# Per-block stream count for the modulation vectors: accumulation on the vector engine, column turn on the tensor engine, and the derived scale and gate columns

A Trainium2 kernel in raw Bass, reviewed for correctness before it was run.

## The reference

~~~python
import jax, jax.numpy as jnp
from jax import lax
import numpy as np
D_MODEL = 1024
BATCH = 1
SEQ = 512
DEPTH = 2
GRID_W = 64
CTX_LEN = 256
HEAD_DIM = 64
ROPE_BASE = 10000.0
EPS = 1e-6
NEG = -1e30
A_Q_HEADS = D_MODEL // (2 * HEAD_DIM)
A_KV_HEADS = 2
WINDOW = 128
BLOCK = 128
B_DV = 128
B_DK = 64
B_HEADS = D_MODEL // (2 * B_DV)
GATE_RANK = 16
GATE_TAU = 16.0
GLA_CHUNK = 64
C_HEADS = D_MODEL // HEAD_DIM
NA_ROWS = 8
NA_COLS = 16
NA_QCOLS = 16
NA_KCOLS = 32
D_FF = -(-8 * D_MODEL // (3 * 256)) * 256
A_Q = A_Q_HEADS * HEAD_DIM
A_KV = A_KV_HEADS * HEAD_DIM
B_QK = B_HEADS * B_DK
B_V = B_HEADS * B_DV
AB_SIZES = (A_Q, A_KV, A_KV, B_QK, B_QK, B_V, B_V, GATE_RANK, GATE_RANK)
AB_SPLITS = [int(s) for s in np.cumsum(AB_SIZES)[:-1]]
AB_IN = int(sum(AB_SIZES))
AB_OUT = A_Q + B_V
N_EVEN = (DEPTH + 1) // 2
N_ODD = DEPTH // 2
kernel_name = "hybrid_window_gla_natten_dit_block"
def rms_norm(x, g):
    xf = x.astype(jnp.float32)
    y = xf * lax.rsqrt(jnp.mean(xf * xf, axis=-1, keepdims=True) + EPS)
    return (y * g.astype(jnp.float32)).astype(x.dtype)
def to_heads(t, n):
    b, s, _ = t.shape
    return t.reshape(b, s, n, -1).transpose(0, 2, 1, 3)
def from_heads(t):
    b, n, s, d = t.shape
    return t.transpose(0, 2, 1, 3).reshape(b, s, n * d)
def axial_angles(T):
    nf = HEAD_DIM // 4
    inv = ROPE_BASE ** (-jnp.arange(nf, dtype=jnp.float32) / nf)
    t = jnp.arange(T)
    row = (t // GRID_W).astype(jnp.float32)
    col = (t % GRID_W).astype(jnp.float32)
    return row[:, None] * inv[None, :], col[:, None] * inv[None, :]
def rope_2d(t, ang_r, ang_c):
    half = t.shape[-1] // 2
    def rot(u, ang):
        u1, u2 = jnp.split(u, 2, axis=-1)
        cos = jnp.cos(ang).astype(u.dtype)
        sin = jnp.sin(ang).astype(u.dtype)
        return jnp.concatenate([u1 * cos - u2 * sin, u2 * cos + u1 * sin], axis=-1)
    return jnp.concatenate([rot(t[..., :half], ang_r), rot(t[..., half:], ang_c)], axis=-1)
def window_attention(q, k, v, qc, kc, vc, sink, need_ctx):
    b, hq, T, dh = q.shape
    hkv = k.shape[1]
    g = hq // hkv
    nb = T // BLOCK
    scale = dh ** -0.5
    qb = q.reshape(b, hkv, g, nb, BLOCK, dh)
    def band(t):
        tp = jnp.pad(t, ((0, 0), (0, 0), (BLOCK, BLOCK), (0, 0))).reshape(b, hkv, nb + 2, BLOCK, dh)
        return jnp.concatenate([tp[:, :, :-2], tp[:, :, 1:-1], tp[:, :, 2:]], axis=3)
    kb, vb = band(k), band(v)
    s_loc = jnp.einsum('bhgnqd,bhnkd->bhgnqk', qb, kb).astype(jnp.float32) * scale
    qpos = jnp.arange(nb)[:, None] * BLOCK + jnp.arange(BLOCK)[None, :]
    kpos = (jnp.arange(nb)[:, None] - 1) * BLOCK + jnp.arange(3 * BLOCK)[None, :]
    valid = ((jnp.abs(qpos[:, :, None] - kpos[:, None, :]) <= WINDOW)
             & (kpos >= 0)[:, None, :] & (kpos < T)[:, None, :])
    s_loc = jnp.where(valid, s_loc, NEG)
    s_ctx = jnp.einsum('bhgnqd,bhld->bhgnql', qb, kc).astype(jnp.float32) * scale
    sink_f = sink.astype(jnp.float32).reshape(1, hkv, g, 1, 1, 1)
    sink_l = jnp.broadcast_to(sink_f, s_loc.shape[:-1] + (1,))
    p = jax.nn.softmax(jnp.concatenate([s_loc, s_ctx, sink_l], axis=-1), axis=-1)
    nk = 3 * BLOCK
    L = kc.shape[2]
    o = (jnp.einsum('bhgnqk,bhnkd->bhgnqd', p[..., :nk].astype(v.dtype), vb)
         + jnp.einsum('bhgnql,bhld->bhgnqd', p[..., nk:nk + L].astype(v.dtype), vc))
    o = o.reshape(b, hq, T, dh)
    oc = None
    if need_ctx:
        qcb = qc.reshape(b, hkv, g, L, dh)
        sc = jnp.einsum('bhgqd,bhkd->bhgqk', qcb, kc).astype(jnp.float32) * scale
        sink_c = jnp.broadcast_to(sink.astype(jnp.float32).reshape(1, hkv, g, 1, 1), sc.shape[:-1] + (1,))
        pc = jax.nn.softmax(jnp.concatenate([sc, sink_c], axis=-1), axis=-1)
        oc = jnp.einsum('bhgqk,bhkd->bhgqd', pc[..., :L].astype(vc.dtype), vc).reshape(b, hq, L, dh)
    return o, oc
def gla_chunked(q, k, v, log_a, s0):
    b, h, T, dk = q.shape
    dv = v.shape[-1]
    n = T // GLA_CHUNK
    r = lambda t: t.reshape(b, h, n, GLA_CHUNK, t.shape[-1])
    q, k, v, la = r(q), r(k), r(v), r(log_a)
    cum = jnp.cumsum(la, axis=3)
    cum_last = cum[:, :, :, -1:, :]
    qg = q * jnp.exp(cum)
    kg = k * jnp.exp(-cum)
    kd = k * jnp.exp(cum_last - cum)
    causal = jnp.tril(jnp.ones((GLA_CHUNK, GLA_CHUNK), dtype=bool))
    att = jnp.where(causal, jnp.einsum('bhncd,bhnsd->bhncs', qg, kg), 0.0)
    o = jnp.einsum('bhncs,bhnsv->bhncv', att, v)
    ds = jnp.einsum('bhncd,bhncv->bhndv', kd, v)
    decay = jnp.exp(cum_last[:, :, :, 0, :])
    def step(s, inp):
        dcy, d = inp
        return dcy[..., None] * s + d, s
    s_fin, s_in = lax.scan(step, s0, (jnp.moveaxis(decay, 2, 0), jnp.moveaxis(ds, 2, 0)))
    s_in = jnp.moveaxis(s_in, 0, 2)
    o = o + jnp.einsum('bhncd,bhndv->bhncv', qg, s_in)
    return o.reshape(b, h, T, dv), s_fin
def gla_final_state(k, v, log_a):
    cum = jnp.cumsum(log_a, axis=2)
    kd = k * jnp.exp(cum[:, :, -1:, :] - cum)
    return jnp.einsum('bhtd,bhtv->bhdv', kd, v)
def bidir_gla(q, k, v, lf, lb, qc, kc, vc, lfc, lbc, need_ctx):
    flip = lambda t: t[:, :, ::-1]
    b, h, _, dk = q.shape
    dv = v.shape[-1]
    oc = None
    if need_ctx:
        zero = jnp.zeros((b, h, dk, dv), jnp.float32)
        oc_f, sc_f = gla_chunked(qc, kc, vc, lfc, zero)
        oc_b, sc_b = gla_chunked(flip(qc), flip(kc), flip(vc), flip(lbc), zero)
        oc = oc_f + flip(oc_b)
    else:
        sc_f = gla_final_state(kc, vc, lfc)
        sc_b = gla_final_state(flip(kc), flip(vc), flip(lbc))
    o_f, _ = gla_chunked(q, k, v, lf, sc_f)
    o_b, _ = gla_chunked(flip(q), flip(k), flip(v), flip(lb), sc_b)
    return o_f + flip(o_b), oc
def parallel_window_gla(hl, hc, w_in, w_out, sink, gf_w, gf_b, gb_w, gb_b, norm_g, ang_r, ang_c, need_ctx):
    def project(h):
        aq, ak, av, bq, bk, bv, bo, rf, rb = jnp.split(h @ w_in, AB_SPLITS, axis=-1)
        log_f = jax.nn.log_sigmoid((rf @ gf_w + gf_b).astype(jnp.float32)) / GATE_TAU
        log_b = jax.nn.log_sigmoid((rb @ gb_w + gb_b).astype(jnp.float32)) / GATE_TAU
        a = (to_heads(aq, A_Q_HEADS), to_heads(ak, A_KV_HEADS), to_heads(av, A_KV_HEADS))
        g = (to_heads(bq, B_HEADS).astype(jnp.float32) * B_DK ** -0.5,
             to_heads(bk, B_HEADS).astype(jnp.float32),
             to_heads(bv, B_HEADS).astype(jnp.float32),
             to_heads(log_f, B_HEADS), to_heads(log_b, B_HEADS))
        return a, g, bo
    (aq, ak, av), (bq, bk, bv, lf, lb), bo = project(hl)
    (aqc, akc, avc), (bqc, bkc, bvc, lfc, lbc), boc = project(hc)
    aq = rope_2d(aq, ang_r, ang_c)
    ak = rope_2d(ak, ang_r, ang_c)
    oa, oac = window_attention(aq, ak, av, aqc, akc, avc, sink, need_ctx)
    ob, obc = bidir_gla(bq, bk, bv, lf, lb, bqc, bkc, bvc, lfc, lbc, need_ctx)
    def gla_out(o, og):
        o = o * lax.rsqrt(jnp.mean(o * o, axis=-1, keepdims=True) + EPS)
        o = o * norm_g.astype(jnp.float32).reshape(B_HEADS, 1, B_DV)
        return from_heads(o).astype(og.dtype) * jax.nn.silu(og)
    yl = jnp.concatenate([from_heads(oa), gla_out(ob, bo)], axis=-1) @ w_out
    yc = None
    if need_ctx:
        yc = jnp.concatenate([from_heads(oac), gla_out(obc, boc)], axis=-1) @ w_out
    return yl, yc
def neighbourhood_attention(q, k, v, kc, vc, rel_bias):
    b, h, T, dh = q.shape
    rows = T // GRID_W
    kh = min(NA_ROWS, rows)
    scale = dh ** -0.5
    n_seg = GRID_W // NA_QCOLS
    kg = k.reshape(b, h, rows, GRID_W, dh)
    vg = v.reshape(b, h, rows, GRID_W, dh)
    qcol = np.arange(GRID_W).reshape(n_seg, NA_QCOLS)
    cs = np.clip(qcol - NA_COLS // 2, 0, GRID_W - NA_COLS)
    seg_start = np.clip(np.arange(n_seg) * NA_QCOLS - NA_COLS // 2, 0, GRID_W - NA_KCOLS)
    keycol = seg_start[:, None] + np.arange(NA_KCOLS)[None, :]
    col_ok = (keycol[:, None, :] >= cs[:, :, None]) & (keycol[:, None, :] < cs[:, :, None] + NA_COLS)
    col_off = np.clip(keycol[:, None, :] - qcol[:, :, None] + NA_COLS - 1, 0, 2 * NA_COLS - 2)
    bias_cols = rel_bias.astype(jnp.float32)[:, :, col_off]
    col_ok = jnp.asarray(col_ok)[:, :, None, :]
    def row_block(args):
        r, q_row = args
        rs = jnp.clip(r - kh // 2, 0, rows - kh)
        k_seg = lax.dynamic_slice_in_dim(kg, rs, kh, axis=2)[:, :, :, keycol]
        v_seg = lax.dynamic_slice_in_dim(vg, rs, kh, axis=2)[:, :, :, keycol]
        q_seg = q_row.reshape(b, h, n_seg, NA_QCOLS, dh)
        s = jnp.einsum('bhjqd,bhrjkd->bhjqrk', q_seg, k_seg).astype(jnp.float32) * scale
        row_off = rs + jnp.arange(kh) - r + NA_ROWS - 1
        bias = bias_cols[:, row_off].transpose(0, 2, 3, 1, 4)
        s = jnp.where(col_ok, s + bias[None], NEG)
        s_loc = s.reshape(b, h, n_seg, NA_QCOLS, kh * NA_KCOLS)
        s_ctx = jnp.einsum('bhjqd,bhld->bhjql', q_seg, kc).astype(jnp.float32) * scale
        p = jax.nn.softmax(jnp.concatenate([s_loc, s_ctx], axis=-1), axis=-1)
        nloc = kh * NA_KCOLS
        p_loc = p[..., :nloc].reshape(b, h, n_seg, NA_QCOLS, kh, NA_KCOLS).astype(v.dtype)
        o = (jnp.einsum('bhjqrk,bhrjkd->bhjqd', p_loc, v_seg)
             + jnp.einsum('bhjql,bhld->bhjqd', p[..., nloc:].astype(vc.dtype), vc))
        return o.reshape(b, h, GRID_W, dh)
    q_rows = jnp.moveaxis(q.reshape(b, h, rows, GRID_W, dh), 2, 0)
    out = lax.map(row_block, (jnp.arange(rows), q_rows))
    return jnp.moveaxis(out, 0, 2).reshape(b, h, T, dh)
def neighbourhood_mixer(hl, hc, w_in, w_out, rel_bias, need_ctx):
    q, k, v = [to_heads(t, C_HEADS) for t in jnp.split(hl @ w_in, 3, axis=-1)]
    qc, kc, vc = [to_heads(t, C_HEADS) for t in jnp.split(hc @ w_in, 3, axis=-1)]
    yl = from_heads(neighbourhood_attention(q, k, v, kc, vc, rel_bias)) @ w_out
    yc = None
    if need_ctx:
        sc = jnp.einsum('bhqd,bhkd->bhqk', qc, kc).astype(jnp.float32) * HEAD_DIM ** -0.5
        pc = jax.nn.softmax(sc, axis=-1).astype(vc.dtype)
        yc = from_heads(jnp.einsum('bhqk,bhkd->bhqd', pc, vc)) @ w_out
    return yl, yc
def swiglu(h, w_in, w_out):
    g, u = jnp.split(h @ w_in, 2, axis=-1)
    return (jax.nn.silu(g) * u) @ w_out
def setup_inputs(seed: int = 0) -> dict:
    key = jax.random.key(seed)
    ks = jax.random.split(key, 24)
    f32 = jnp.float32
    nrm = lambda k, shape, fan_in: jax.random.normal(k, shape, f32) * fan_in ** -0.5
    gain = lambda k, shape: 1.0 + 0.02 * jax.random.normal(k, shape, f32)
    return {
        "x": jax.random.normal(ks[0], (BATCH, SEQ, D_MODEL), f32),
        "c": jax.random.normal(ks[1], (BATCH, D_MODEL), f32),
        "ctx": jax.random.normal(ks[2], (BATCH, CTX_LEN, D_MODEL), f32),
        "c_ctx": jax.random.normal(ks[3], (D_MODEL,), f32),
        "w_mod": 0.5 * nrm(ks[4], (DEPTH, D_MODEL, 6 * D_MODEL), D_MODEL),
        "b_mod": 0.02 * jax.random.normal(ks[5], (DEPTH, 6 * D_MODEL), f32),
        "g_mix_pre": gain(ks[6], (DEPTH, D_MODEL)),
        "g_mix_post": gain(ks[7], (DEPTH, D_MODEL)),
        "g_ffn_pre": gain(ks[8], (DEPTH, D_MODEL)),
        "g_ffn_post": gain(ks[9], (DEPTH, D_MODEL)),
        "w_ffn_in": nrm(ks[10], (DEPTH, D_MODEL, 2 * D_FF), D_MODEL),
        "w_ffn_out": nrm(ks[11], (DEPTH, D_FF, D_MODEL), D_FF),
        "ab_w_in": nrm(ks[12], (N_EVEN, D_MODEL, AB_IN), D_MODEL),
        "ab_w_out": nrm(ks[13], (N_EVEN, AB_OUT, D_MODEL), AB_OUT),
        "a_sink": jax.random.normal(ks[14], (N_EVEN, A_Q_HEADS), f32),
        "gla_gate_f_w": nrm(ks[15], (N_EVEN, GATE_RANK, B_QK), GATE_RANK),
        "gla_gate_f_b": 0.1 * jax.random.normal(ks[16], (N_EVEN, B_QK), f32),
        "gla_gate_b_w": nrm(ks[17], (N_EVEN, GATE_RANK, B_QK), GATE_RANK),
        "gla_gate_b_b": 0.1 * jax.random.normal(ks[18], (N_EVEN, B_QK), f32),
        "gla_norm_g": gain(ks[19], (N_EVEN, B_V)),
        "na_w_in": nrm(ks[20], (N_ODD, D_MODEL, 3 * D_MODEL), D_MODEL),
        "na_w_out": nrm(ks[21], (N_ODD, D_MODEL, D_MODEL), D_MODEL),
        "na_rel_bias": 0.1 * jax.random.normal(ks[22], (N_ODD, C_HEADS, 2 * NA_ROWS - 1, 2 * NA_COLS - 1), f32),
    }
def reference(x, c, ctx, c_ctx, w_mod, b_mod, g_mix_pre, g_mix_post, g_ffn_pre, g_ffn_post,
              w_ffn_in, w_ffn_out, ab_w_in, ab_w_out, a_sink, gla_gate_f_w, gla_gate_f_b,
              gla_gate_b_w, gla_gate_b_b, gla_norm_g, na_w_in, na_w_out, na_rel_bias):
    T = x.shape[1]
    ang_r, ang_c = axial_angles(T)
    xl, xc = x, ctx
    for i in range(DEPTH):
        need_ctx = i < DEPTH - 1
        ml = (jax.nn.silu(c) @ w_mod[i] + b_mod[i])[:, None, :]
        mc = jax.nn.silu(c_ctx) @ w_mod[i] + b_mod[i]
        sh1, sc1, gt1, sh2, sc2, gt2 = jnp.split(ml, 6, axis=-1)
        csh1, csc1, cgt1, csh2, csc2, cgt2 = jnp.split(mc, 6, axis=-1)
        hl = rms_norm(xl, g_mix_pre[i]) * (1.0 + sc1) + sh1
        hc = rms_norm(xc, g_mix_pre[i]) * (1.0 + csc1) + csh1
        if i % 2 == 0:
            j = i // 2
            yl, yc = parallel_window_gla(hl, hc, ab_w_in[j], ab_w_out[j], a_sink[j],
                                         gla_gate_f_w[j], gla_gate_f_b[j], gla_gate_b_w[j], gla_gate_b_b[j],
                                         gla_norm_g[j], ang_r, ang_c, need_ctx)
        else:
            j = i // 2
            yl, yc = neighbourhood_mixer(hl, hc, na_w_in[j], na_w_out[j], na_rel_bias[j], need_ctx)
        xl = xl + gt1 * rms_norm(yl, g_mix_post[i])
        fl = swiglu(rms_norm(xl, g_ffn_pre[i]) * (1.0 + sc2) + sh2, w_ffn_in[i], w_ffn_out[i])
        xl = xl + gt2 * rms_norm(fl, g_ffn_post[i])
        if need_ctx:
            xc = xc + cgt1 * rms_norm(yc, g_mix_post[i])
            fc = swiglu(rms_norm(xc, g_ffn_pre[i]) * (1.0 + csc2) + csh2, w_ffn_in[i], w_ffn_out[i])
            xc = xc + cgt2 * rms_norm(fc, g_ffn_post[i])
    return xl
_drawn_inputs = setup_inputs
def setup_inputs(seed=0):
    import zlib
    import numpy as np
    out = dict(_drawn_inputs(seed))
    spreads = {}
    factors = {'g_mix_pre': 4.401,
     'g_mix_post': 7.03,
     'g_ffn_pre': 5.18,
     'g_ffn_post': 7.042,
     'a_sink': 64.0,
     'gla_gate_f_b': 5.285,
     'gla_gate_b_b': 6.475,
     'gla_norm_g': 8.0,
     'na_rel_bias': 8.0}
    for name, (base, spread) in spreads.items():
        noise = np.random.default_rng([zlib.crc32(name.encode()), seed]).standard_normal(out[name].shape)
        drawn = base * np.exp(spread * noise) if base else spread * noise
        out[name] = __import__('jax').numpy.asarray(drawn.astype(out[name].dtype))
    for name, factor in factors.items():
        out[name] = (out[name] * factor).astype(out[name].dtype)
    return out
~~~

## The kernel before

This version passed the check below.

Parts that the change does not touch are left out, as marked.

~~~python
from contextlib import ExitStack
import numpy as np
import concourse.bass as bass
from concourse import mybir
F32, F32R, BF16 = mybir.dt.float32, mybir.dt.float32r, mybir.dt.bfloat16
ALU, ACT = mybir.AluOpType, mybir.ActivationFunctionType
AX = mybir.AxisListType.X
P = 128
D = 1024
KT = D // P
SEQ, CTX = 512, 256
LT, CT = SEQ // P, CTX // P
NT = LT + CT
TOK = SEQ + CTX
DFF = 2816
FT = DFF // P
FH = FT // 2
AQ, AKV, BQK, BV, RANK = 512, 128, 256, 512, 16
C_AQ, C_AK, C_AV = 0, AQ, AQ + AKV
C_BQ = C_AV + AKV
C_BK = C_BQ + BQK
C_BV = C_BK + BQK
C_BO = C_BV + BV
AB_IN = C_BO + BV + 2 * RANK
CH = 64
GRID = 64
EPS = 1e-6
NEG = -1e30
SCALE = 0.125
RAW, RING, ACC = 3, 3, 2
BIAS_ROW = 31
BIAS_HEAD = 15 * BIAS_ROW
BIAS_PAD = 16
BIAS_RUN = 7 * BIAS_ROW + 48
L_TILES, C_TILES = list(range(LT)), list(range(LT, NT))
UNIT = 1024
# ... lines 37 to 132 left out
def build(nc, a, out):
# ... lines 134 to 157 left out
    with ExitStack() as ctx:
        def sb(name, shape, dt=F32, scope=ctx):
            return scope.enter_context(nc.sbuf_tensor(name, shape, dt))
# ... lines 161 to 183 left out
        c_col = sb("c_col", [P, KT, 2])
        mod_col = sb("mod_col", [P, 12, 2, KT])
        pre_a = sb("pre_a", [P, 4, 2, KT])
        gate_col = sb("gate_col", [P, 4, 2, KT])
        half_neg = sb("half_neg", [P, 8])
        one_col = sb("one_col", [P, 1])
# ... lines 190 to 242 left out
        PS = ctx.enter_context(nc.psum_tensor("ps", [P, 8, 512], F32))
        def ps(bank, lo, hi, p0=0, p1=P):
            return PS[p0:p1].rearrange("p b n -> p (b n)")[:, bank * 512 + lo:bank * 512 + hi]
        def sem(name):
            return ctx.enter_context(nc.semaphore(name))
# ... lines 248 to 250 left out
            "consts_in", "par_in", "x_in", "gw_zero", "gw_in", "rel_in", "stored"))
        gl_av = sem("gl_av")
        ident_in, masks_done = sem("ident_in"), sem("masks_done")
        w_lo_dve, w_acc, pre_half = sem("w_lo_dve"), sem("w_acc"), sem("pre_half")
        (w_hi_done, w_lo_done, w_used, w_direct, tm_done) = map(sem, (
            "w_hi_done", "w_lo_done", "w_used", "w_direct", "tm_done"))
        (small_done, par_turned, par_done, c_done) = map(sem, ("small_done", "par_turned", "par_done", "c_done"))
        (mod_copied, mod_turned, mod_done, mod_der) = map(sem, ("mod_copied", "mod_turned", "mod_done", "mod_der"))
        (gb_ready, gb_done) = map(sem, ("gb_ready", "gb_done"))
        (pre_ssq, pre_ms, pre_rs, pre_xs, pre_tr, pre_full, pre_hi, pre_lo) = map(sem, (
            "pre_ssq", "pre_ms", "pre_rs", "pre_xs", "pre_tr", "pre_full", "pre_hi", "pre_lo"))
        (post_y, post_ssq, post_ms, post_rs, post_n, post_x) = map(sem, (
            "post_y", "post_ssq", "post_ms", "post_rs", "post_n", "post_x"))
        (v_act, v_dve, fe_act, fe_dve, rope_m, rope_done, bo_done, fe1_act) = map(sem, (
            "v_act", "v_dve", "fe_act", "fe_dve", "rope_m", "rope_done", "bo_done", "fe1_act"))
        (ff_silu, ff_full, ff_hi, ff_lo, half_done) = map(sem, ("ff_silu", "ff_full", "ff_hi", "ff_lo", "half_done"))
        at_c, at_b = sem("at_c"), sem("at_b")
        (at_s, at_r, at_m, at_p, at_t, at_e, at_o) = map(sem, (
            "at_s", "at_r", "at_m", "at_p", "at_t", "at_e", "at_o"))
        (at_shift, at_sink, at_den, at_rinv, at_on, at_f, at_hi, at_lo) = map(sem, (
            "at_shift", "at_sink", "at_den", "at_rinv", "at_on", "at_f", "at_hi", "at_lo"))
        (gl_z, gl_abs, gl_exp, gl_ln, gl_la, gl_cum, gl_eq, gl_ek, gl_dec, gl_q, gl_k, gl_kt, gl_ktc) = map(sem, (
            "gl_z", "gl_abs", "gl_exp", "gl_ln", "gl_la", "gl_cum", "gl_eq", "gl_ek", "gl_dec", "gl_q", "gl_k",
            "gl_kt", "gl_ktc"))
        (gl_ds, gl_u, gl_s, gl_att, gl_msk, gl_o, gl_ssq, gl_ms, gl_rs, gl_on, gl_f, gl_full, gl_hi, gl_lo) = map(
            sem, ("gl_ds", "gl_u", "gl_s", "gl_att", "gl_msk", "gl_o", "gl_ssq", "gl_ms", "gl_rs", "gl_on", "gl_f",
                  "gl_full", "gl_hi", "gl_lo"))
        TM = [("v0", 6), ("out0L", 4), ("out0C", 2), (("fo0L", 0), 4), (("fo0L", 1), 4), ("fo0C", 2), ("v1L", 4),
              ("v1C", 2), ("out1L", 4), (("fo1L", 0), 4), (("fo1L", 1), 4)]
        tm_base, n = {}, 0
        for name, tiles in TM:
            tm_base[name] = (n, tiles)
            n += tiles - 1
        PRE = {"mix0": 0, "ffn0L": 6, "ffn0C": 10, "mix1": 12, "ffn1L": 18}
        POST = {"out0L": 0, "out0C": 4, "fo0L": 6, "fo0C": 10, "out1L": 12, "fo1L": 16}
        FI = {("fi0L", 0): 0, ("fi0L", 1): FH, "fi0C": 2 * FH, ("fi1L", 0): 4 * FH, ("fi1L", 1): 5 * FH}
        n_groups = {0: NT, 1: 2 * LT}
        STEPS = {0: attention_steps(0), 1: attention_steps(1)}
        STEP0 = {0: 0, 1: len(STEPS[0])}
        GROUP0 = {0: 0, 1: n_groups[0]}
        f_order = [8, 9, 10, 11, 0, 1, 2, 3, 4, 5, 6, 7]
        b_order = [11, 10, 9, 8, 7, 6, 5, 4, 3, 2, 1, 0]
        def wait_tm(eng, name, i, k_units):
            base, tiles = tm_base[name]
            if i == tiles - 1:
                eng.wait_ge(w_used, sp(name) + k_units)
            else:
                eng.wait_ge(tm_done, base + i + 1)
        def in0_bank(i):
            return 4 if i == 14 else 2 * (i % 2)
        def qk_bank(i):
            return 6 + i if i < 2 else 2 * (i % 2)
        def low_ready(s):
            return (w_lo_dve if by_dve[s] else w_lo_done), low_no[s] + 1
        def acc_place(b):
            return gate_b if b == 1 else xs if b < 6 else mod_acc
        def acc_slot(n):
            if n < 5 * KT:
                return (prob0, prob0_t)[n % ACC][:].rearrange("p a n -> p (a n)")[:, 0:UNIT]
            return mod_raw[:, n % ACC, :]
        def low_part(eng, u):
            raw = unit_of_split[u]
            width = sum(w for _, _, w, _ in units[raw][1]) * (KT if units[raw][1][0][0] == "fm" else 1)
            eng.wait_ge(w_hi_done, u + 1)
            if u >= RING:
                eng.wait_ge(w_used, u - RING + 1)
            eng.tensor_tensor(w_lo[:, u % RING, 0:width], w_raw[:, ring_no[raw] % RAW, 0:width],
                              w_hi[:, u % RING, 0:width].bitcast(F32), ALU.subtract).then_inc(low_ready(u)[0], 1)
        def bcast(ap, n):
            return bass.AP(ap.tensor, ap.offset, [list(x) for x in ap.ap] + [[0, n]])
        def group_out(layer, t, g, f):
            if layer == 0:
                return lambda h: h[:, 4 * g + f, t * P:(t + 1) * P], lambda x: x
            return (lambda h: h[:, 4 * g + f, 0:SEQ].rearrange("p (r b c) -> p b r c", b=8, c=8)[:, 2 * t:2 * t + 2],
                    lambda x: x.rearrange("p (b r c) -> p b r c", b=2, c=8))
        def tile_of(h, name, t):
            if name == "mix1" and t < LT:
                return h[:, :, 0:SEQ].rearrange("p k (b n) -> p k b n", b=8)[:, :, :, 16 * t:16 * t + 16]
            return h[:, :, t * P:(t + 1) * P]
        def full_tile(name, t):
            x = full[:]
            return x.rearrange("p k (b n) -> p k b n", b=8) if name == "mix1" and t < LT else x
        def turned(name, t, k, n):
            dst, src = full[:, k, :], ps(pre_bank(name, n), k * P, (k + 1) * P)
            if name == "mix1" and t < LT:
                return (dst.rearrange("p (b r c) -> p r b c", b=8, c=8), src.rearrange("p (r b c) -> p r b c", b=8, c=8))
            return dst, src
        def rel_load(g, part=0):
            b, r = divmod(part, 8)
            p = 64 * b + 8 * r
            first = BIAS_PAD + (8 * g + 7) * BIAS_HEAD + (7 - r) * BIAS_ROW - 1 - 8 * b
            first = 2 * BIAS_PAD + 16 * BIAS_HEAD - 1 - (first + BIAS_RUN - 1)
            return (rel, rel_last)[g][p:p + 8], bass.AP(a["rel_rev"].tensor, first, [[1, 8], [BIAS_HEAD, 8], [1, BIAS_RUN]])
        gb_base, gb_after = [0, 2, 4, 5], [0, 6, 12, 16]
        gb_need = {"out0L": (1, 2), "out0C": (1, 2), "fo0L": (3, 4), "fo0C": (3, 4), "out1L": (5, 5), "fo1L": (6, 6)}
        tm_name = {"out0L": "out0L", "out0C": "out0C", "fo0C": "fo0C", "out1L": "out1L"}
        n_y = {"fo0L": 0, "fo1L": LT}
        full_free = {"out0L": (at_f, n_groups[0]), "out0C": (pre_lo, PRE["ffn0C"]), "fo0L": (pre_lo, PRE["mix1"]),
                     "fo0C": (pre_lo, PRE["mix1"] + LT)}
        def post_place(name, i):
            return x_res[:, LT + i % 2, :] if name in ("out1L", "fo1L") else full[:].rearrange("p k n -> p (k n)")
        def post_add(eng, name, i, t):
            eng.wait_ge(post_n, POST[name] + i + 1)
            eng.tensor_tensor(x_res[:, t, :], x_res[:, t, :], post_place(name, i), ALU.add).then_inc(post_x, 1)
        posts_before = {"mix0": 0, "ffn0L": 4, "ffn0C": 6, "ffn1L": 0}
        PRE_MOD = {"mix0": (0, 0), "ffn0L": (3, 1), "ffn0C": (3, 1), "mix1": (6, 2), "ffn1L": (9, 3)}
        def pre_bank(name, n):
            return {"mix0": 2, "ffn0L": 0}.get(name, 4) + 2 * (n % 2)
        def tm_bank(name, i):
# ... lines 360 to 418 left out
        def _(pool):
# ... lines 420 to 428 left out
            def root(ssq, m, r, width, n_done, s_ssq, s_ms, s_rs, sums=1):
                pool.wait_ge(s_ssq, sums * (n_done + 1))
                pool.tensor_scalar(m, ssq, 1.0 / width, EPS, ALU.mult, ALU.add).then_inc(s_ms, 1)
                pool.wait_ge(s_ms, n_done + 1)
                pool.tensor_tensor(r, m, half_neg[:, 0:m.shape[1]], ALU.pow).then_inc(s_rs, 1)
# ... lines 434 to 471 left out
            for i, (t, g, h) in enumerate(STEPS[1]):
# ... lines 473 to 476 left out
                run = (rel, rel_last)[g][:, 7 - h, BIAS_RUN - 1 - 16 * d0:BIAS_RUN - 16 * d0]
                run = bass.AP(run.tensor, run.offset,
                              [list(run.ap[0]), [-8, 2 * len(near)], [-BIAS_ROW, 8], [-1, 8]])
                split = lambda x: x.rearrange("p (b r c) -> p b r c", r=8, c=8)
                pool.wait_ge(rel_in, 16 * 32)
# ... lines 482 to 485 left out
                pool.tensor_tensor(split(bias_m[:, i % 2, 0:len(near) * P]), run,
                                   split(near_b[:, t, d0 * P:(d0 + len(near)) * P]), ALU.add).then_inc(at_b, 1)
            feed(sp("out1L") + 7)
            feed(sp(("fi1L", 0)) + RING - 2)
# ... lines 490 to 498 left out
        def _(act):
# ... lines 500 to 521 left out
            def pre_high(name, i, tiles):
# ... lines 523 to 525 left out
                free_full(act, name, i)
                act.wait_ge(mod_der, 2 * j + 1)
                act.wait_ge(mod_done, b + 1)
                for k in range(KT // 2):
                    last = act.activation(*turned(name, t, k, n), ACT.Identity, bias=mod_col[:, b, lc, k:k + 1], scale=pre_a[:, j, lc, k:k + 1])
                last.then_inc(pre_half, 1)
                act.wait_ge(pre_half, n + 1)
# ... lines 533 to 566 left out
            def attention(layer, meanwhile):
                steps, a0, g0 = STEPS[layer], STEP0[layer], GROUP0[layer]
                prob = (prob0, prob1)[layer]
                def softmax(i):
# ... lines 571 to 573 left out
                    if a >= 2:
                        act.wait_ge(at_t, a - 1)
                    act.activation(prob[:, i % 2, 0:n], ps(2 * (i % 2), 0, n), ACT.Exp, bias=negm[:, g % 2, h:h + 1],
                                   scale=SCALE if layer == 0 else 1.0,
                                   accum_out=rowsum[:, g % 2, h:h + 1]).then_inc(at_p, 1)
# ... lines 579 to 655 left out
            for t in range(NT):
                act.wait_ge(gl_exp, t + 1)
                act.activation(la[:, t, :], la[:, t, :], ACT.Ln, bias=one_col[:]).then_inc(gl_ln, 1)
            for t in range(NT):
                act.wait_ge(gl_cum, t + 1)
# ... lines 661 to 755 left out
        def _(dve):
            def pre_scale(name, i, tiles):
# ... lines 758 to 761 left out
                dve.tensor_scalar(xs[:, n % 2, :], x_res[:, tiles[i], :], rs_pre[:, n:n + 1], None,
                                  ALU.mult).then_inc(pre_xs, 1)
            def pre_modulate(name, i, tiles):
                n, lc, (b, j) = PRE[name] + i, int(tiles[i] >= LT), PRE_MOD[name]
                dve.wait_ge(pre_tr, n + 1)
                free_full(dve, name, i)
                dve.wait_ge(mod_der, 2 * j + 1)
                dve.wait_ge(mod_done, b + 1)
                for k in range(KT // 2, KT):
                    last = dve.tensor_scalar(*turned(name, tiles[i], k, n), pre_a[:, j, lc, k:k + 1], mod_col[:, b, lc, k:k + 1], ALU.mult, ALU.add)
                last.then_inc(pre_full, 1)
            def pre_low(name, i, tiles):
                n, t = PRE[name] + i, tiles[i]
                dve.wait_ge(pre_hi, n + 1)
                dve.tensor_tensor(tile_of(h_lo, name, t), full_tile(name, t), tile_of(h_hi, name, t).bitcast(F32),
                                  ALU.subtract).then_inc(pre_lo, 1)
            def pre_rest(name, tiles, scaled=0):
                for i in range(scaled, min(2, len(tiles))):
                    pre_scale(name, i, tiles)
                for i in range(len(tiles)):
                    pre_modulate(name, i, tiles)
                    if 2 <= i + 2 < len(tiles):
                        pre_scale(name, i + 2, tiles)
                    pre_low(name, i, tiles)
            def post_norm(name, i, t, k_units=None):
                n, lc = POST[name] + i, int(t >= LT)
                src = ps(tm_bank(name, i), 0, D) if k_units else y_half[:, i, :]
                dve.wait_ge(post_rs, n + 1)
                dve.wait_ge(gb_done, gb_need[name][lc])
                if n:
                    dve.wait_ge(post_x, n)
                if name in full_free:
                    dve.wait_ge(*full_free[name])
                dve.scalar_tensor_tensor(post_place(name, i), src, rs_post[:, n:n + 1], gate_b[:, lc, :], ALU.mult,
                                         ALU.mult).then_inc(post_n, 1)
                if name != "fo0L":
                    post_add(dve, name, i, t)
            def take_half(name, k_units):
                for i in range(LT):
                    wait_tm(dve, name, i, k_units)
                    dve.tensor_copy(y_half[:, i, :], ps(2 * i, 0, D)).then_inc(half_done, 1)
            def add_half(name, short, k_units):
                for i in range(LT):
                    wait_tm(dve, name, i, k_units)
                    dve.wait_ge(half_done, LT * (1 + (short == "fo1L")))
                    dve.tensor_tensor(y_half[:, i, :], y_half[:, i, :], ps(2 * i, 0, D), ALU.add).then_inc(post_y, 1)
            acc_done = [0]
            def accumulate(s):
                while acc_done[0] < len(acc_unit) and acc_after[acc_done[0]] <= s + 1:
                    n = acc_done[0]
                    b, k = 1 + n // KT, n % KT
                    acc, w = acc_place(b), acc_slot(n)
                    dve.wait_ge(acc_landed[n % ACC], landed_value[acc_unit[n]])
                    if k:
                        dve.wait_ge(w_acc, n)
                    elif b > 1:
                        dve.wait_ge(mod_turned, b)
                    if k == 0 and b == 2:
                        dve.wait_ge(pre_tr, NT)
                    for v in range(2):
                        if k == 0:
                            last = dve.tensor_scalar(acc[:, v, :], w, c_col[:, k, v:v + 1], None, ALU.mult)
                        else:
                            last = dve.scalar_tensor_tensor(acc[:, v, :], w, c_col[:, k, v:v + 1], acc[:, v, :],
                                                            ALU.mult, ALU.add)
                    last.then_inc(w_acc, 1)
                    acc_done[0] += 1
            def modulation(b, bank=7):
                l, i = divmod(b, 6)
                dve.wait_ge(mod_turned, b + 1)
                bias = bias_col[:, b * KT:(b + 1) * KT]
                bias = bass.AP(bias.tensor, bias.offset, [list(bias.ap[0]), [0, 2], [1, KT]])
                dve.tensor_tensor(mod_col[:, b], ps(bank, 0, 2 * KT).rearrange("p (k v) -> p v k", v=2), bias,
                                  ALU.add).then_inc(mod_done, 1)
                if i in (0, 3):
                    return
                which = {1: 0, 2: 0, 4: 1, 5: 1}[i]
                gain = {1: 0, 2: 16, 4: 32, 5: 48}[i] + l * KT
                gain = par_col[:, gain:gain + KT]
                gain = bass.AP(gain.tensor, gain.offset, [list(gain.ap[0]), [0, 2], [1, KT]])
                dve.wait_ge(mod_done, b + 1)
                if i in (1, 4):
                    dve.scalar_tensor_tensor(pre_a[:, 2 * l + which], mod_col[:, b], 1.0, gain, ALU.add,
                                             ALU.mult).then_inc(mod_der, 1)
                else:
                    dve.tensor_tensor(gate_col[:, 2 * l + which], mod_col[:, b], gain, ALU.mult).then_inc(mod_der, 1)
            fed = [0]
            def feed(s):
                while fed[0] <= s:
                    if by_dve[fed[0]]:
                        low_part(dve, fed[0])
                    fed[0] += 1
            def ffn_in(name, n_js, width, hooks=None):
                s, f0 = sp(name), FI[name]
                for j in range(n_js):
                    f = f0 + j
                    dve.wait_ge(w_used, s + 2 * j + 2)
                    dve.wait_ge(ff_silu, f + 1)
                    if f >= 2:
                        dve.wait_ge(ff_lo, f - 1)
                    dve.tensor_tensor(hid_f[:, f % 2, 0:width], silu_g[:, f % 2, 0:width],
                                      ps(2 * (f % 2) + 1, 0, width), ALU.mult).then_inc(ff_full, 1)
                    if by_dve[s]:
                        feed(s + 2 * j + 1 + RING)
                    dve.wait_ge(ff_hi, f + 1)
                    dve.tensor_tensor(hid_lo[:, j * width:(j + 1) * width], hid_f[:, f % 2, 0:width],
                                      hid_hi[:, j * width:(j + 1) * width].bitcast(F32), ALU.subtract)\
                        .then_inc(ff_lo, 1)
                    if hooks and j in hooks:
                        hooks[j]()
                    if by_dve[s]:
                        feed(s + 2 * j + 2 + RING)
                    if name[0] == "fi0L":
                        accumulate(s + 2 * j + 3)
            def attention(layer):
                steps, a0, g0 = STEPS[layer], STEP0[layer], GROUP0[layer]
                prob_t = (prob0_t, prob1_t)[layer]
                def maximum(i, between):
                    a, n = a0 + i, s_cols(layer, i)
                    g, h = g0 + i // 8, steps[i][2]
                    dve.wait_ge(at_s, a + 1)
                    if a >= 2:
                        dve.wait_ge(at_m, a - 1)
                    raw = raw_max[:, a % 2:a % 2 + 1]
                    if layer == 0:
                        dve.tensor_reduce(raw, ps(2 * (i % 2), 0, n), AX, ALU.max).then_inc(at_r, 1)
                    else:
                        t = steps[i][0]
                        near = local_tiles(t)
                        m = len(near) * P
                        dve.tensor_reduce(ctx_max[:, a % 2:a % 2 + 1], ps(2 * (i % 2), m, n), AX, ALU.max)\
                            .then_inc(at_c, 1)
                        dve.wait_ge(at_b, i + 1)
                        dve.wait_ge(at_c, i + 1)
                        dve.tensor_tensor_reduce(ps(2 * (i % 2), 0, m), ps(2 * (i % 2), 0, m), bias_m[:, i % 2, 0:m],
                                                 1.0, ctx_max[:, a % 2:a % 2 + 1], ALU.add, ALU.max,
                                                 raw).then_inc(at_r, 1)
                    between()
                    dve.wait_ge(at_r, a + 1)
                    if layer == 0:
                        dve.tensor_scalar(negm[:, g % 2, h:h + 1], raw_max[:, a % 2:a % 2 + 1], -SCALE,
                                          nsink[:, h:h + 1], ALU.mult, ALU.min).then_inc(at_m, 1)
                    else:
                        dve.tensor_scalar(negm[:, g % 2, h:h + 1], raw_max[:, a % 2:a % 2 + 1], -1.0, None,
                                          ALU.mult).then_inc(at_m, 1)
                def evacuate(i):
                    a, n = a0 + i, s_cols(layer, i)
# ... lines 909 to 912 left out
                def group_end(gi):
# ... lines 914 to 916 left out
                    if layer == 0:
                        dve.wait_ge(at_sink, g + 1)
                        dve.tensor_tensor(sm[:, 2, :], den, sm[:, 1, :], ALU.add).then_inc(at_den, 1)
                        dve.wait_ge(at_den, g + 1)
                        den = sm[:, 2, :]
# ... lines 922 to 927 left out
                    dve.tensor_tensor(full[:, 4 * (g % 2):4 * (g % 2) + 4, :].rearrange(
                        "p a n -> p (a n)").rearrange("p (h d) -> p h d", h=8),
                        ps(6 + gi % 2, 0, 512).rearrange("p (h d) -> p h d", h=8), bcast(sm[:, 3, :], 64),
                        ALU.mult).then_inc(at_on, 1)
                def low(gi):
                    t, grp, _ = steps[8 * gi]
# ... lines 934 to 939 left out
                def shift(gi):
                    g = g0 + gi
                    dve.wait_ge(at_m, a0 + 8 * gi + 8)
                    if g:
                        dve.wait_ge(at_sink, g)
                    dve.tensor_tensor(sm[:, 0, :], negm[:, g % 2, :], sink[:], ALU.add).then_inc(at_shift, 1)
                n_pairs = len(steps) // 2
                for p in range(n_pairs + 5):
# ... lines 948 to 963 left out
            dve.wait_ge(par_in, 16 * 9)
            dve.tensor_scalar(nsink[:], sink[:], -1.0, None, ALU.mult)
            dve.wait_ge(par_turned, 2)
            dve.tensor_copy(bias_col[:], ps(6, 0, 96))
# ... lines 968 to 982 left out
            for i in range(15):
                s = sp("in0") + i
                if i < 6:
# ... lines 986 to 988 left out
                    if i:
                        dve.wait_ge(rope_done, i)
                    dve.tensor_tensor(rope_t[:, 0], lat, cos[:], ALU.mult)
                    dve.stream_shuffle(rope_t[:, 1], lat, [(q + 16) % 32 for q in range(32)]).then_inc(fe_dve, 1)
                    dve.wait_ge(fe_dve, i + 1)
                    dve.tensor_tensor(rope_t[:, 1], rope_t[:, 1], sin[:], ALU.mult).then_inc(rope_m, 1)
                    dve.wait_ge(rope_m, i + 1)
                    dve.tensor_tensor(dst, rope_t[:, 0], rope_t[:, 1], ALU.add).then_inc(rope_done, 1)
                elif 10 <= i < 14:
                    dve.wait_ge(fe_act, i + 1)
                    dve.tensor_scalar(b_o[:, i - 10], b_o[:, i - 10], par_col[:, 64 + i - 10:65 + i - 10], None,
                                      ALU.mult).then_inc(bo_done, 1)
                if i in (0, 6, 10):
                    modulation({0: 2, 6: 3, 10: 4}[i])
# ... lines 1003 to 1009 left out
            for t in range(NT):
# ... lines 1011 to 1015 left out
                for d in range(2):
                    last = dve.tensor_tensor(qg[:, 2 * d:2 * d + 2, cols], qg[:, 2 * d:2 * d + 2, cols],
                                             b_q[:, :, cols], ALU.mult)
                last.then_inc(gl_q, 1)
                dve.wait_ge(gl_ek, t + 1)
                for d in range(2):
                    last = dve.tensor_tensor(kg[:, 2 * d:2 * d + 2, cols], kg[:, 2 * d:2 * d + 2, cols],
                                             b_k[:, :, cols], ALU.mult)
                last.then_inc(gl_k, 1)
            for t in range(NT):
# ... lines 1026 to 1030 left out
            for i in range(2 * NT - 1):
# ... lines 1032 to 1034 left out
                for d in range(2):
# ... lines 1036 to 1039 left out
                    else:
                        last = dve.tensor_tensor(state[:, i, m], state[:, i - 1, m], ds, ALU.add)
                last.then_inc(gl_u, 1)
                dve.wait_ge(gl_u, i + 1)
                for d, chunk in enumerate((f_order[i], b_order[i])):
                    dve.tensor_tensor(state[:, i, 2 * d:2 * d + 2], state[:, i, 2 * d:2 * d + 2],
                                      bcast(decay[:, 2 * d:2 * d + 2, chunk], P), ALU.mult).then_inc(gl_s, 1)
            fg = b_q[:].rearrange("p a n -> p (a n)")[:, 0:512]
            on = b_k[:].rearrange("p a n -> p (a n)")[:, 0:512]
            def gla_mask(t):
# ... lines 1050 to 1052 left out
                for d in range(2):
                    m = tri[:, d]
                    m = bass.AP(m.tensor, m.offset, [list(m.ap[0]), [0, 2], [1, P]])
                    for b in range(2):
                        last = dve.tensor_tensor(
                            att_m[:, d].rearrange("p (a b n) -> p b a n", a=2, b=2)[:, b],
                            ps(2 * d + b, 0, 256).rearrange("p (h n) -> p h n", h=2), m, ALU.mult)
                last.then_inc(gl_msk, 1)
            def gla_gate(t):
# ... lines 1062 to 1065 left out
                dve.tensor_tensor(fg.rearrange("p (h n) -> p h n", h=4),
                                  ps(4 + 2 * (t % 2), 0, 512).rearrange("p (h n) -> p h n", h=4), b_o[:, :, cols],
                                  ALU.mult).then_inc(gl_full, 1)
                dve.wait_ge(gl_hi, t + 1)
                dve.tensor_tensor(h_lo[:, 4:8, cols], fg.rearrange("p (h n) -> p h n", h=4),
                                  h_hi[:, 4:8, cols].bitcast(F32), ALU.subtract).then_inc(gl_lo, 1)
            gla_mask(0)
            for t in range(NT):
# ... lines 1074 to 1078 left out
                for b in range(2):
                    last = dve.tensor_tensor(on.rearrange("p (a b n) -> p b a n", a=2, b=2)[:, b],
                                             ps(4 + 2 * (t % 2) + b, 0, 256).rearrange("p (h n) -> p h n", h=2),
                                             bcast(gla_rs[:, t, b:4:2], P), ALU.mult)
                last.then_inc(gl_on, 1)
                if t:
# ... lines 1085 to 1136 left out
            for i in range(LT):
                post_norm("fo1L", i, i)
        @block.tensor
        def _(pe):
            readers = {}
# ... lines 1142 to 1169 left out
                    w = {"hi": w_hi[:, s % RING], "lo": w_lo[:, s % RING]}
                    for x, y in (("hi", "hi"), ("hi", "lo"), ("lo", "hi")):
                        for o, c, n in where(i):
                            mm = pe.matmul(o, act(x, k, t), w[y][:, c:c + n],
                                           start=k == 0 and (x, y) == ("hi", "hi") and first_in_bank(name, i, c),
                                           stop=k == n_units - 1 and x == "lo", skip_group_check=True)
                    if i == len(tiles) - 1:
                        mm.then_inc(w_used, 1)
                    elif k == n_units - 1:
                        mm.then_inc(tm_done, 1)
                for i, t in enumerate(tiles) if lead else ():
                    before(i)
                    for k in range(lead):
                        if i == 0:
                            split_ready(s0 + k)
                        one(k, i, t)
                for k in range(lead, n_units):
                    if ready:
                        ready(k)
                    split_ready(s0 + k)
                    for i, t in enumerate(tiles):
                        if k == 0 and before:
                            before(i)
                        one(k, i, t)
                    if after:
                        after(k)
            def first_in_bank(name, i, c):
                return not (name == "v0" and c == 0 and i not in (0, 4))
            def h_act(x, k, t):
                return (h_hi if x == "hi" else h_lo)[:, k, t * P:(t + 1) * P]
            def two_halves(name):
                return lambda i: [(ps(tm_bank(name, i) + n, 0, 512), 512 * n, 512) for n in range(2)]
            def modulation_rows():
                claim(0, 1)
                for k in range(KT):
                    pe.wait_ge(landed[ring_no[2 * k] % RAW], landed_value[2 * k])
                    for n in range(2):
                        mm = pe.matmul(ps(n, 0, 512, 0, 2), c_col[:, k, :],
                                       w_raw[:, ring_no[2 * k] % RAW, n * 512:(n + 1) * 512], start=k == 0,
                                       stop=k == KT - 1)
                    mm.then_inc(w_direct, 1)
                read_by((0, 1), (mod_copied, 1))
            def turn_rows():
                claim(6)
                pe.wait_ge(mod_copied, 1)
                for k in range(KT):
                    mm = pe.transpose(ps(6, 2 * k, 2 * k + 2), full[0:2, k, :], ident[0:2, 0:2])
                mm.then_inc(mod_turned, 1)
                read_by((6,), (mod_done, 1))
            def modulation(b):
                acc = acc_place(b)
                claim(7)
                pe.wait_ge(w_acc, KT * b)
                for k in range(KT):
                    for v in range(2):
                        mm = pe.matmul(ps(7, 2 * k + v, 2 * k + v + 1), acc[:, v, k * P:(k + 1) * P], one_col[:],
                                       start=True, stop=True)
                mm.then_inc(mod_turned, 1)
                read_by((7,), (mod_done, b + 1))
            def pre_turn(name, tiles):
                for i in tiles:
                    n = PRE[name] + i
                    b = pre_bank(name, n)
                    claim(b, b + 1)
                    pe.wait_ge(pre_xs, n + 1)
                    for k in range(KT):
                        mm = pe.transpose(ps(b, k * P, (k + 1) * P), xs[:, n % 2, k * P:(k + 1) * P], ident[:])
                    mm.then_inc(pre_tr, 1)
                    read_by((b, b + 1), (pre_full, n + 1), (pre_half, n + 1))
            def gate_rows(j, n_lc):
                pe.wait_ge(mod_der, 2 * j + 2)
                for lc in range(n_lc):
                    claim(4 + 2 * lc, 5 + 2 * lc)
                    for k in range(KT):
                        col = gate_col[:, j, lc, k:k + 1]
                        mm = pe.matmul(ps(4 + 2 * lc, k * P, (k + 1) * P),
                                       bass.AP(col.tensor, col.offset, [list(col.ap[0]), [0, P]]), ident[:],
                                       start=True, stop=True)
                    mm.then_inc(gb_ready, 1)
                    read_by((4 + 2 * lc, 5 + 2 * lc), (gb_done, gb_base[j] + lc + 1))
            def ffn_in(name, n_js, col0, width, hooks=None, halves=None):
                s, f0 = sp(name), FI[name]
                for j in range(n_js):
                    f = f0 + j
                    if j == 0 and halves:
                        for half in range(2):
                            pe.wait_ge(pre_lo, PRE[halves] + (half + 1) * LT // 2)
                            for up in range(2):
                                bank = 2 * (f % 2) + up
                                if half == 0:
                                    claim(bank)
                                at, n = half * width // 2, width // 2
                                fm_unit(s + up, [(ps(bank, at, at + n), col0 + at, n)], half == 1)
                                read_by((bank,), (ff_full, f + 1) if up else (ff_silu, f + 1))
                        continue
                    for up in range(2):
                        bank = 2 * (f % 2) + up
                        claim(bank)
                        fm_unit(s + 2 * j + up, [(ps(bank, 0, width), col0, width)])
                        read_by((bank,), (ff_full, f + 1) if up else (ff_silu, f + 1))
                    if hooks and j in hooks:
                        hooks[j]()
            def ffn_out(name, fi, n_units, tiles, width, base):
                f0 = FI[fi]
                hid = {"hi": hid_hi, "lo": hid_lo}
                tm_product(name, n_units,
                           lambda x, k, t: hid[x][:, k * width + (t - base) * P:k * width + (t - base + 1) * P],
                           tiles, two_halves(name), ready=lambda k: pe.wait_ge(ff_lo, f0 + k + 1))
            def attention(layer, start):
# ... lines 1279 to 1546 left out
INPUTS = ["x", "c", "ctx", "c_ctx", "w_mod", "b_mod", "g_mix_pre", "g_mix_post", "g_ffn_pre", "g_ffn_post", "w_ffn_in",
          "w_ffn_out", "ab_w_in", "ab_w_out", "a_sink", "gla_gate_f_w", "gla_gate_f_b", "gla_gate_b_w",
          "gla_gate_b_b", "gla_norm_g", "na_w_in", "na_w_out"]
def kernel(**inputs):
# ... lines 1551 to 1556 left out
    handles = {name: nc.dram_tensor(f"in_{name}", v.shape, mybir.dt.from_np(v.dtype), kind="ExternalInput").ap()
               for name, v in arrays.items()}
    out = nc.dram_tensor("out_y", (1, SEQ, D), F32, kind="ExternalOutput").ap()
# ... lines 1560 to 1563 left out
~~~

## The change

The adaptive modulation is computed as twelve blocks of 1024 values, six per layer, each for two conditioning streams: latent and context. The last layer returns only the latent, so its context stream needs just the shift and scale ahead of the mixer. A helper `streams(b)` gives two streams for blocks 0 to 7 and one for blocks 8 to 11. The vector-engine accumulation, the tensor-engine column sums and the derivation of `mod_col`, `pre_a` and `gate_col` then skip the unused context half, saving vector and tensor instructions.

~~~diff
--- before.py
+++ after.py
@@ -301,8 +301,10 @@
         def qk_bank(i):
             return 6 + i if i < 2 else 2 * (i % 2)
         def low_ready(s):
             return (w_lo_dve if by_dve[s] else w_lo_done), low_no[s] + 1
+        def streams(b):
+            return 2 if b < 8 else 1
         def acc_place(b):
             return gate_b if b == 1 else xs if b < 6 else mod_acc
         def acc_slot(n):
             if n < 5 * KT:
@@ -817,9 +819,9 @@
                     elif b > 1:
                         dve.wait_ge(mod_turned, b)
                     if k == 0 and b == 2:
                         dve.wait_ge(pre_tr, NT)
-                    for v in range(2):
+                    for v in range(streams(b)):
                         if k == 0:
                             last = dve.tensor_scalar(acc[:, v, :], w, c_col[:, k, v:v + 1], None, ALU.mult)
                         else:
                             last = dve.scalar_tensor_tensor(acc[:, v, :], w, c_col[:, k, v:v + 1], acc[:, v, :],
@@ -828,24 +830,26 @@
                     acc_done[0] += 1
             def modulation(b, bank=7):
                 l, i = divmod(b, 6)
                 dve.wait_ge(mod_turned, b + 1)
+                n = streams(b)
                 bias = bias_col[:, b * KT:(b + 1) * KT]
-                bias = bass.AP(bias.tensor, bias.offset, [list(bias.ap[0]), [0, 2], [1, KT]])
-                dve.tensor_tensor(mod_col[:, b], ps(bank, 0, 2 * KT).rearrange("p (k v) -> p v k", v=2), bias,
-                                  ALU.add).then_inc(mod_done, 1)
+                bias = bass.AP(bias.tensor, bias.offset, [list(bias.ap[0]), [0, n], [1, KT]])
+                dve.tensor_tensor(mod_col[:, b, 0:n], ps(bank, 0, 2 * KT).rearrange("p (k v) -> p v k", v=2)[:, 0:n],
+                                  bias, ALU.add).then_inc(mod_done, 1)
                 if i in (0, 3):
                     return
                 which = {1: 0, 2: 0, 4: 1, 5: 1}[i]
                 gain = {1: 0, 2: 16, 4: 32, 5: 48}[i] + l * KT
                 gain = par_col[:, gain:gain + KT]
-                gain = bass.AP(gain.tensor, gain.offset, [list(gain.ap[0]), [0, 2], [1, KT]])
+                gain = bass.AP(gain.tensor, gain.offset, [list(gain.ap[0]), [0, n], [1, KT]])
                 dve.wait_ge(mod_done, b + 1)
                 if i in (1, 4):
-                    dve.scalar_tensor_tensor(pre_a[:, 2 * l + which], mod_col[:, b], 1.0, gain, ALU.add,
+                    dve.scalar_tensor_tensor(pre_a[:, 2 * l + which, 0:n], mod_col[:, b, 0:n], 1.0, gain, ALU.add,
                                              ALU.mult).then_inc(mod_der, 1)
                 else:
-                    dve.tensor_tensor(gate_col[:, 2 * l + which], mod_col[:, b], gain, ALU.mult).then_inc(mod_der, 1)
+                    dve.tensor_tensor(gate_col[:, 2 * l + which, 0:n], mod_col[:, b, 0:n], gain,
+                                      ALU.mult).then_inc(mod_der, 1)
             fed = [0]
             def feed(s):
                 while fed[0] <= s:
                     if by_dve[fed[0]]:
@@ -1220,9 +1224,9 @@
                 acc = acc_place(b)
                 claim(7)
                 pe.wait_ge(w_acc, KT * b)
                 for k in range(KT):
-                    for v in range(2):
+                    for v in range(streams(b)):
                         mm = pe.matmul(ps(7, 2 * k + v, 2 * k + v + 1), acc[:, v, k * P:(k + 1) * P], one_col[:],
                                        start=True, stop=True)
                 mm.then_inc(mod_turned, 1)
                 read_by((7,), (mod_done, b + 1))
~~~

## The check

The check is the build for the chip, then a run in the instruction-level simulator with its race detector on. The run must end, and the outputs must be finite and agree with the reference within bounds. The ways it can end:

A. it passes
B. a data race: two accesses to the same memory (SBUF, PSUM or DRAM) that nothing orders, a PSUM bank conflict among them
C. a semaphore race: a wait that different increments can meet, or an increment or clear that is not ordered with a wait and can change what the wait sees
D. deadlock or hang: instructions wait on each other for ever, whether the build finds the cycle, the simulator stops, or the run times out
E. NaN or inf turns up in an output or on the way
F. wrong values: finite, but they differ from the reference by more than the check allows
G. a read of memory that was never written or still holds another tile's data, or an access out of bounds
H. the build refuses the kernel: no space, an operand or instruction that the hardware rules do not allow, or a check of the builder such as low-precision accumulation
I. the chip stops the program with an error

## The review, before the run

**Which blocks still need context.** `divmod(b, 6)` puts layer 1 at b = 6..11: shift 6, scale 7, gate 8, FFN shift 9, FFN scale 10, FFN gate 11. The reference with `need_ctx` false still forms `hc` from `csh1` and `csc1`, which are blocks 6 and 7. `cgt1`, `csh2`, `csc2` and `cgt2` of that layer are never used. The limit `b < 8` is therefore exact.

**Cells that are no longer written.** These are `mod_col[:, 8:12, 1]`, `pre_a[:, 3, 1]` and `gate_col[:, 2:4, 1]`. A read of any of them would give NaN, so each reader matters.
- `pre_modulate` and `pre_high` use `PRE_MOD`. `mix1` is (6, 2), so it reads `mod_col[:, 6, lc]` and `pre_a[:, 2, lc]`, written by blocks 6 and 7 with both streams.
- `ffn1L` is (9, 3) and holds only latent tiles. Its PRE range starts at 18 and no `ffn1C` exists, so `lc` is 0.
- `gate_rows(j, n_lc)` reads `gate_col[:, j, lc]`. Its call sites are not shown. `gb_base = [0, 2, 4, 5]` leaves one row for j = 2, and `gb_need` for `fo1L` is (6, 6), which leaves one for j = 3. Lane 1 is not read.
- `post_norm` for `out1L` and `fo1L` has t < 4, so `gate_b[:, 0]`.

**Lane order.** `c_col[:, k, v]`, PSUM column `2k + v`, `mod_col[:, b, v]` and `lc` share one index, and `lc = 0` is the latent. Keeping v = 0 keeps the right stream.

**Accumulator.** Blocks 8 to 11 use `mod_acc`. DVE writes `acc[:, 0]` and PE reads the same lane, because both loops use `streams(b)`. At k = 0, `dve.wait_ge(mod_turned, b)` orders the overwrite after the PE pass of block b-1: `turn_rows` gives 1 and each later block one more. At k > 0, `dve.wait_ge(w_acc, n)` orders the read of the previous sum. The increment now sits on the v = 0 instruction, the very producer of those bytes.

**Semaphore counts.** `last.then_inc(w_acc, 1)` stays outside the v loop, once per unit, so PE's `w_acc >= KT * b` holds: 64 for b = 8, 88 for b = 11. `mm.then_inc(mod_turned, 1)` stays once per block. `mod_done` and `mod_der` each keep one increment per instruction. No wait value changes. `last` and `mm` are always bound, since the loop runs at least once.

**Raw weight slots.** Reuse of `mod_raw[:, n % ACC]` can still be keyed on `w_acc`, whose increment follows the last read of that slot.

**PSUM bank 7.** With one stream, PE writes columns 0, 2, ..., 14, each with `start=True`. DVE reads `rearrange("p (k v) -> p v k", v=2)[:, 0:1]`, which is start 0, step 2, count 8: exactly those columns. The PSUM page of the Trainium skill says a starting matmul clears the written bits of the bank but leaves the data. That already happened sixteen times per block and nothing accumulates here. `claim(7)` and `read_by((7,), (mod_done, b + 1))` are unchanged.

**Shapes.** For n = 1 the output is [128, 1, 8], the PSUM view is [128, 1, 8], and `bias` and `gain` are `[[.., 128], [0, 1], [1, 8]]`. All match, and a count-1 free dimension with step 0 is legal. All operands start at partition 0, with only one tensor input from PSUM. For n = 2 the slices equal the earlier full views.

**Block 0.** `modulation_rows` and `turn_rows` still produce both columns, and `streams(0)` is 2.

**Same-engine order.** `dve.wait_ge(mod_done, b + 1)` still separates the write of `mod_col` from its use in `pre_a` and `gate_col`.

**Numerics.** The surviving operations are the same, in the same order.

The least trusted place is the hidden `gate_rows` call sites for j = 2 and j = 3, where a lane count of 2 would read unwritten `gate_col`. The `gb_base` and `gb_need` tables exclude it.

Chances: A 95%, B 1%, C 0.5%, D 0.5%, E 0.7%, F 0.8%, G 1%, H 0.4%, I 0.1%.

Forecast: A.

## The result

The version passed the check.

## Which parts matter

Each of these was run through the same check:

- the change without its part at lines 832 to 835 (from `bias = bias_col[:, b * KT:(b + 1) * KT]`) of the kernel before: was refused by the build ("IndexError: slice (Some(0), Some(29), None) for dimension 2 is out of range [0, 2] for [128, 4, 2, 8] /   line 1563, in kernel: build(nc, handles, out) /   line 757, in build: @block.vector")
- the change without its part at lines 841 to 847 (from `gain = bass.AP(gain.tensor, gain.offset, [list(gain.ap[0]), [0, 2], [1`) of the kernel before: read memory that it had not written, or went out of bounds ("RuntimeError: Attempt to read data for sbuf tensor mod_col (id: 28) accessed memory that's partially uninitialized")

## Why

The change holds because the write side and the read side of lane 1 shrink together for blocks 8 to 11, and no later reader that the run reached wants the cells that stay empty.

**The threshold.** `return 2 if b < 8 else 1` keeps both streams for blocks 6 and 7. `PRE_MOD` maps `mix1` to (6, 2), so its context tiles read `mod_col[:, 6, 1]` and `pre_a[:, 2, 1]`, which come from blocks 6 and 7. A threshold of 7 would leave `mod_col[:, 7, 1]` and `pre_a[:, 2, 1]` unwritten for those tiles (not run).

**The nearest reader of the empty lane.** It is `modulation` itself. It writes `mod_col[:, b, 0:n]` and then reads it back for `pre_a` or `gate_col`. With the second half left at full width, the run stopped on "Attempt to read data for sbuf tensor mod_col (id: 28) accessed memory that's partially uninitialized". Taken in order of b, the first block with one stream and a derived product is b = 8. There `divmod(8, 6)` gives i = 2, so the old `gate_col` line reads `mod_col[:, 8]` with lane 1 never written. By the same reading the old `pre_a` line would read the empty lane at b = 10, so the `0:n` slices are needed in both branches once the write is narrowed; the run reverted both branches together, not one at a time.

**The name `n`.** The run without the part at lines 832 to 835 failed for a different reason than wide operands. `n = streams(b)` belongs to that part. Without it, `n` inside `modulation` is the `n` of `build`, left by `n += tiles - 1` over `TM`: 5+3+1+3+3+1+3+1+3+3+3 = 29. That is the `Some(29)` in the IndexError, raised on a [128, 4, 2, 8] tensor, the shape of `pre_a` and `gate_col`. So this run shows that the local binding is needed. It does not test a full-width read of bank 7 or a full-width write of `mod_col`.

**PSUM columns.** For one stream PE writes columns `2 * k`, that is 0, 2, ..., 14. DVE reads them through `rearrange("p (k v) -> p v k", v=2)[:, 0:n]`, which selects the same eight. Each matmul has `start=True, stop=True`, so nothing accumulates. The column stride of 2 stayed in both places. Packing only one side would have paired wrong columns (not run).

**Semaphores.** `last.then_inc(w_acc, 1)` and `mm.then_inc(mod_turned, 1)` are outside the stream loop. `w_acc` still rises by 8 per block, so `pe.wait_ge(w_acc, KT * b)` waits for 64 at b = 8 and 88 at b = 11. Moving an increment inside the loop would have made the count depend on the stream count (not run).

**Accumulator reuse.** At k = 0, `dve.wait_ge(mod_turned, b)` holds the overwrite of `mod_acc` until PE has finished block b - 1. At k > 0, `dve.wait_ge(w_acc, n)` orders the read of the running sum.

**What is not settled.** The two `range(streams(b))` loops were not reverted one at a time. With only the PE loop left at 2, PE would read the lane 1 sums that block 7 left in `mod_acc` and write odd columns that nobody reads; that looks harmless (not run). The `gate_rows` call sites are left out. The pass, beside the uninitialised-read refusal above, is what shows that they do not read the empty lanes.

## On a chip

The simulator refuses a read of unwritten SBUF, as the second reduced run shows; whether a chip would flag such a read is supported by nothing shown. Stale PSUM columns are no concern for the kept lane: the Trainium skill's page "PSUM — Partial Sum Buffer" says a starting matmul overwrites its own columns, and the code starts every one of these matmuls. The time saved by the dropped instructions was not measured in anything shown.

## The review in hindsight

The forecast was right. Two steps decided it. One was tying `b < 8` to `PRE_MOD`, with `mix1` needing blocks 6 and 7 in both streams. The other was listing the cells that go unwritten, "`mod_col[:, 8:12, 1]`, `pre_a[:, 3, 1]` and `gate_col[:, 2:4, 1]`", and following them to readers.

The list of readers left out the closest one, the derived products inside `modulation`. They were covered only under shapes and same-engine order, while the second run shows that this is where a mismatch is caught first.

The statement that such a read "would give NaN" was also loose: the run shows a refusal of the uninitialised read, which is letter G and not E. Neither point affects the forecast.

The least trusted place, the `gate_rows` calls for j = 2 and j = 3, was argued from `gb_base` and `gb_need`, and the review said plainly that the call sites are not shown. The pass agrees with that argument.

## What to carry to other kernels

When a producer is narrowed to fewer lanes, list the cells that are no longer written and follow every reader, beginning with the next instructions of the same function. Here a full-width re-read of `mod_col` was enough to stop the run. In nested builder functions, check that a short name such as `n` is bound locally before it is used. In the first reduced run, which lacked the local binding, the outer loop's leftover value of 29 was taken silently and appeared only as a slice out of range.
